# A change to a kernel

A Trainium2 kernel in raw Bass. Each change is traced through the code before it is run; then its result is given, and at the end why.

## The inputs

From the reference program:

~~~python
D_MODEL = 1024
BATCH = 1
SEQ = 256
DEPTH = 2
GRID_W = 64
CTX_LEN = 256
N_EVEN = (DEPTH + 1) // 2
N_ODD = DEPTH // 2
N_MOD = 6
FNET_GROUPS = 4
FNET_GROUP_DIM = 128
FNET_WIDTH = FNET_GROUPS * FNET_GROUP_DIM
NA_HEADS = 8
NA_HEAD_DIM = 64
NA_WIDTH = NA_HEADS * NA_HEAD_DIM
NA_KH_MAX = 8
NA_KW = 16
EVEN_IN_WIDTH = FNET_WIDTH + 3 * NA_WIDTH
EVEN_MIX_WIDTH = FNET_WIDTH + NA_WIDTH
GQA_Q_HEADS = 12
GQA_KV_HEADS = 3
GQA_HEAD_DIM = 64
GQA_Q_WIDTH = GQA_Q_HEADS * GQA_HEAD_DIM
GQA_KV_WIDTH = GQA_KV_HEADS * GQA_HEAD_DIM
Q_BLOCK = 128
ROPE_THETA = 10000.0
S5_GROUPS = 16
S5_GROUP_DIM = 16
S5_WIDTH = S5_GROUPS * S5_GROUP_DIM
S5_STATE = 64
S5_DT_MIN = 0.001
S5_DT_MAX = 0.1
ODD_IN_WIDTH = GQA_Q_WIDTH + 2 * GQA_KV_WIDTH + S5_WIDTH
ODD_MIX_WIDTH = GQA_Q_WIDTH + S5_WIDTH
D_FF_DENSE = 2816
N_EXPERTS = 8
TOP_K = 2
D_FF_EXPERT = 3584
EPS = 1e-6
NEG_INF = -1e30
kernel_name = 'hybrid_fourier_natten_gqa_s5_moe_dit'
~~~

The reference program's inputs, by name, type and shape:

~~~text
x: float32 [1, 256, 1024]
c: float32 [1, 1024]
ctx: float32 [1, 256, 1024]
c_ctx: float32 [1024]
ev_mod_w: float32 [1, 1024, 6144]
ev_mod_b: float32 [1, 6144]
ev_norm_mix: float32 [1, 1024]
ev_norm_ffn: float32 [1, 1024]
ev_w_in: float32 [1, 1024, 2048]
ev_q_gain: float32 [1, 64]
ev_k_gain: float32 [1, 64]
ev_rpb: float32 [1, 8, 15, 31]
ev_w_out: float32 [1, 1024, 1024]
ev_ffn_w1: float32 [1, 1024, 2816]
ev_ffn_w3: float32 [1, 1024, 2816]
ev_ffn_w2: float32 [1, 2816, 1024]
od_mod_w: float32 [1, 1024, 6144]
od_mod_b: float32 [1, 6144]
od_norm_mix: float32 [1, 1024]
od_norm_ffn: float32 [1, 1024]
od_w_in: float32 [1, 1024, 1408]
od_q_gain: float32 [1, 64]
od_k_gain: float32 [1, 64]
od_s5_a_re: float32 [1, 2, 16, 64]
od_s5_a_im: float32 [1, 2, 16, 64]
od_s5_log_step: float32 [1, 2, 16]
od_s5_b_re: float32 [1, 2, 16, 64, 16]
od_s5_b_im: float32 [1, 2, 16, 64, 16]
od_s5_c_re: float32 [1, 2, 16, 16, 64]
od_s5_c_im: float32 [1, 2, 16, 16, 64]
od_s5_d: float32 [1, 256]
od_s5_glu_w: float32 [1, 256, 256]
od_s5_glu_b: float32 [1, 256]
od_w_out: float32 [1, 1024, 1024]
od_router_w: float32 [1, 1024, 8]
od_router_b: float32 [1, 8]
od_exp_w1: float32 [1, 8, 1024, 3584]
od_exp_w3: float32 [1, 8, 1024, 3584]
od_exp_w2: float32 [1, 8, 3584, 1024]
~~~

## The kernel

This version passes the check below. Parts that the changes do not touch are left out, as marked.

~~~python
from contextlib import ExitStack
import numpy as np
import concourse.bass as bass
from concourse import mybir
F32 = mybir.dt.float32
F32R = mybir.dt.float32r
I32 = mybir.dt.int32
ALU = mybir.AluOpType
ACT = mybir.ActivationFunctionType
AX = mybir.AxisListType.X
P = 128
D = 1024
DC = D // P
# ... lines 14 to 17 left out
HD = 64
NA_HEADS, NA_KW, NA_DR = 8, 16, 15
ROWS = SEQ // GRID_W
QH, KVH = 12, 3
S5_GROUPS, S5_DIM, S5_STATE = 16, 16, 64
PAIRS = S5_GROUPS // 2
UNITS = 2 * PAIRS
# ... lines 25 to 28 left out
EPS = 1e-6
RPB_PAD = 127
RING, HALVES, HALF = 3, 6, 2048
# ... lines 32 to 39 stand in the diff
GATHER_AT = 8
E_UNITS = 2 * (W13_SLOTS + W2_SLOTS)
AHEAD = 3
F_UNITS = 2 * (UP_SLOTS + DOWN_SLOTS)
PASSES = ((0, 0), (0, 1), (1, 0))
RES_FFN = 8 * len(FG)
C_ID, C_REV, C_TRI, C_ONE, C_IOTA, C_MASK, C_COS, C_SIN = 0, 128, 256, 384, 512, 640, 704, 832
C_ALL = 960
V_COND, V_NORM, V_MODB, V_ARE, V_AIM, V_STEP, V_D, V_GLUB = 0, 16, 48, 144, 160, 176, 192, 194
V_HEAD, V_RB = 196, 452
V_RW = 460
V_ALL = 524
H_EQ, H_EK, H_OQ, H_OK = range(4)
M_SH1, M_SC1, M_G1, M_SH2, M_SC2, M_G2 = range(0, 48, 8)
S_R, S_PW = 21, 22
# ... lines 55 to 57 left out
def constants():
# ... lines 59 to 68 left out
    freq = 10000.0 ** (-np.arange(HD // 4, dtype=np.float32) / np.float32(HD // 4))
# ... lines 70 to 85 left out
def build(nc, a, out, stop=99):
    ctx = ExitStack()
    with ctx:
        def sb(name, shape, dt=F32):
            return ctx.enter_context(nc.sbuf_tensor(name, shape, dt))
        def sem(name):
            return ctx.enter_context(nc.semaphore(name))
        bank = [ctx.enter_context(nc.psum_tensor(f"bank{i}", [P, 512], F32)) for i in range(8)]
# ... lines 94 to 99 left out
        X = sb("X", [P, TILES, D])
        with ExitStack() as mixing:
            def mix(name, shape, dt=F32):
                return mixing.enter_context(nc.sbuf_tensor(name, shape, dt))
            S = mix("S", [P, 6656])
            HT = mix("HT", [P, 4096])
            B = mix("B", [P, FC * TOK])
        with ExitStack() as dense:
# ... lines 108 to 113 left out
            with nc.sbuf_tensor("gTr", [P, 2, max(FG), TOK], F32R) as gTr:
# ... lines 115 to 126 left out
        vec = sb("vec", [P, V_ALL])
        silc = sb("silc", [P, DC, 2])
        mod = [sb(f"mod{i}", [P, 48, 2]) for i in range(2)]
# ... lines 130 to 132 left out
        hss = sb("hss", [P, QH])
# ... lines 134 to 136 left out
        ident = cst[:, C_ID:C_ID + P]
        rev = cst[:, C_REV:C_REV + P]
        hT = HT[:, :].rearrange("p (c t) -> p c t", c=DC)
        xn = B[:, 0:TILES * D].rearrange("p (t d) -> p t d", t=TILES)
# ... lines 141 to 147 stand in the diff
        T1 = S[:, 4096:5120].rearrange("p (b n) -> p b n", b=2)
        dft = S[:, 5120:6400]
        bias = S[:, 0:1024].rearrange("p (b n) -> p b n", b=2)
        bias_raw = B[:, 8192:9216].rearrange("p (b n) -> p b n", b=2)
        prob = S[:, 1024:2560].rearrange("p (b n) -> p b n", b=3)
        pT = S[:, 2560:4608].rearrange("p (b k q) -> p b k q", b=2, k=4)
        s5v = sb("s5v", [P, 32, UNITS])
# ... lines 155 to 162 left out
        C5 = [B[:, 9984 + 512 * i:10496 + 512 * i].rearrange("p (u n) -> p u n", u=UNITS) for i in range(2)]
        gluw = B[:, 1536:2048].rearrange("p (k n) -> p k n", k=2)
# ... lines 165 to 181 stand in the diff
        gTall = B[:, 4352:6400].rearrange("p (e t) -> p e t", e=NE)
        gpick = B[:, 6400:8448].rearrange("p (t e s) -> p t e s", t=2, e=NE)
# ... lines 184 to 187 left out
        half_landed = [sem(f"half{i}_landed") for i in range(HALVES)]
        split_hi, split_lo, unit_done = sem("split_hi"), sem("split_lo"), sem("unit_done")
# ... lines 190 to 197 stand in the diff
            sem("in_psum"), sem("in_copied"), sem("in_squared"), sem("in_summed"), sem("in_normed"), sem("head_ready"))
        qk_turned, qk_act, qk_dve = sem("qk_turned"), sem("qk_act"), sem("qk_dve")
        four_a, four_t, four_b, four_o = sem("four_a"), sem("four_t"), sem("four_b"), sem("four_o")
        bias_landed = [sem("bias0_landed"), sem("bias1_landed")]
        bias_ready, bias_used = sem("bias_ready"), sem("bias_used")
        scores, row_max, exp_done, prob_ready, prob_turned, pt_ready, o_psum, o_ready = (
            sem("scores"), sem("row_max"), sem("exp_done"), sem("prob_ready"), sem("prob_turned"),
            sem("pt_ready"), sem("o_psum"), sem("o_ready"))
        gate_psum, gate_ready = sem("gate_psum"), sem("gate_ready")
        res_psum, res_gated, res_done = sem("res_psum"), sem("res_gated"), sem("res_done")
        up_silu, g_full, g_hi, g_lo = sem("up_silu"), sem("g_full"), sem("g_hi"), sem("g_lo")
        ht_hi, ht_lo = sem("ht_hi"), sem("ht_lo")
        mean_ready, root_ready = sem("mean_ready"), sem("root_ready")
        s5_rden, s5_raw, s5_c, s5_bbar, s5_turned, s5_bt_act, s5_bt_dve = (
            sem("s5_rden"), sem("s5_raw"), sem("s5_c"), sem("s5_bbar"), sem("s5_turned"),
            sem("s5_bt_act"), sem("s5_bt_dve"))
        s5_small, s5_table, s5_bu, s5_bu_used, s5_s, s5_y = (
            sem("s5_small"), sem("s5_table"), sem("s5_bu"), sem("s5_bu_used"), sem("s5_s"), sem("s5_y"))
        y5_ready, y5_gelu, glu_landed, glu_psum, glu_sig, ssm_ready = (
            sem("y5_ready"), sem("y5_gelu"), sem("glu_landed"), sem("glu_psum"), sem("glu_sig"), sem("ssm_ready"))
        logits, top_gap, top_exp, sel_ready, ranks, flag_ready = (
            sem("logits"), sem("top_gap"), sem("top_exp"), sem("sel_ready"), sem("ranks"), sem("flag_ready"))
        pick_ready, gpick_turned, gta_act, gta_dve = (
            sem("pick_ready"), sem("gpick_turned"), sem("gta_act"), sem("gta_dve"))
        e_gather, xf_act, xf_dve, xe_hi, xe_lo, e_silu, e_gated, e_turned, heT_hi, heT_lo = (
            sem("e_gather"), sem("xf_act"), sem("xf_dve"), sem("xe_hi"), sem("xe_lo"), sem("e_silu"),
            sem("e_gated"), sem("e_turned"), sem("heT_hi"), sem("heT_lo"))
        y_act, y_dve, e_scatter, e_added, gte_ready = (
            sem("y_act"), sem("y_dve"), sem("e_scatter"), sem("e_added"), sem("gte_ready"))
        final_ready, halves_reused = sem("final_ready"), sem("halves_reused")
        out_done = sem("out_done")
        block = ctx.enter_context(nc.Block())
        def part(i, h, n=HALF):
            return (WR if i == 0 else rest)[:, h % HALVES, 0:n]
        def slot(i):
            return ring[:, 2 * (i % RING):2 * (i % RING) + 2, :].rearrange("p h n -> p (h n)")
# ... lines 234 to 247 stand in the diff
            if i < S_OUT_E:
# ... lines 249 to 258 stand in the diff
        IN_COLS = [(0, 512), (512, 256), (768, 384), (1152, 256)]
        IN_JOBS = [(n, t) for n in range(4) for t in range(LAT_TILES if n < 2 else TILES)]
        ATTN_E = 4 * NA_HEADS
        def unit_width(g):
            what = F_ORDER[g]
            return HALF if what[0] == "up" else FG[what[1]] // 2 * 512
        NORMS = [(0, M_SH1, M_SC1, 4, 0), (0, M_SH2, M_SC2, 4, 8),
                 (1, M_SH1, M_SC1, 4, 8 + RES_FFN), (1, M_SH2, M_SC2, 2, 12 + RES_FFN)]
        def XN(q):
            return xnf if q == 1 else xn
        GATES = [(0, M_G1, 2), (0, M_G2, 2), (1, M_G1, 1), (1, M_G2, 1)]
        qT, kT = hT[:, 0:4], hT[:, 4:8]
        def even_jobs():
            jobs = []
            for h in range(NA_HEADS):
                rows = slice(64 * (h % 2), 64 * (h % 2) + HD)
                for t in range(2):
                    jobs.append((qT[rows, h // 2, t * P:(t + 1) * P], kT[rows, h // 2, :], TOK,
                                 [hn[:, 3, k, h * HD:(h + 1) * HD] for k in range(4)], h % 2, h, 0))
            for h in range(NA_HEADS):
                rows = slice(64 * (h % 2), 64 * (h % 2) + HD)
                for t in range(2, 4):
                    jobs.append((qT[rows, h // 2, t * P:(t + 1) * P], kT[rows, h // 2, SEQ:], CTX,
                                 [hn[:, 3, 2 + k, h * HD:(h + 1) * HD] for k in range(2)], h % 2, h, 1))
            return jobs
        EVEN_JOBS = even_jobs()
        ODD_JOBS = [(qTo[64 * (h % 2):64 * (h % 2) + HD, h // 2, t * P:(t + 1) * P],
                     kTo[64 * (h % 2):64 * (h % 2) + HD, h // 4, :], TOK,
                     [vn[:, k, (h // 4) * HD:(h // 4 + 1) * HD] for k in range(4)], h % 2, h, 0)
# ... lines 288 to 290 left out
        def _(sp):
            def load(i, parts):
                if i >= RING:
                    sp.wait_ge(*read(i - RING))
                for k, (dst, src) in enumerate(parts):
                    sp.dma_start(dst, src).then_inc(half_landed[(2 * i + k // 2) % HALVES], 16)
            def columns(i, w, lo, n):
                dst = slot(i)[:, 0:DC * n].rearrange("p (k n) -> p k n", k=DC)
                src = w.rearrange("(k p) n -> p k n", p=P)[:, :, lo:lo + n]
                load(i, [(dst[:, k:k + 2], src[:, k:k + 2]) for k in range(0, DC, 2)])
            def up_slot(i, n):
                dst = slot(i).rearrange("p (m k n) -> p m k n", m=2, k=DC)
# ... lines 303 to 305 left out
            def down_slot(i, q, d):
                k0, ks = sum(FG[:q]), FG[q] // 2
                dst = ring[:, 2 * (i % RING):2 * (i % RING) + 2, 0:ks * 512].rearrange("p h (k n) -> p h k n", k=ks)
                src = a["ev_ffn_w2"][0].rearrange("(k p) n -> p k n", p=P)[:, :, 512 * d:512 * d + 512]
# ... lines 310 to 316 stand in the diff
                columns(S_OUT_E + n, a["ev_w_out"][0], 512 * n, 512)
# ... lines 318 to 326 stand in the diff
                columns(S_OUT_O + n, a["od_w_out"][0], 512 * n, 512)
            if stop <= 14:
                return
            def expert_half(e, n, u, wait):
                h = (2 * S_MOE + u) % HALVES
                if wait:
                    sp.wait_ge(unit_done, F_UNITS + E_UNITS * n + u - HALVES + 1)
                    sp.sem_inc(halves_reused, 1)
                if u < 2 * W13_SLOTS:
                    m, k = divmod(u, 2)
                    dst = ring[:, h, :].rearrange("p (k m n) -> p k m n", k=4, m=2)
                    for i, w in enumerate((a["od_exp_w1"], a["od_exp_w3"])):
# ... lines 339 to 341 left out
                else:
                    r0 = 2 * P * (u - 2 * W13_SLOTS)
                    for i in range(2):
                        sp.dma_start(ring[:, h, i * D:(i + 1) * D],
                                     a["od_exp_w2"][0, bass.ds(e, 1), r0 + i * P:r0 + (i + 1) * P, :]
                                     .rearrange("o p n -> p (o n)")).then_inc(half_landed[h], 16)
            def expert_weights(rnd):
                for u in range(HALVES):
# ... lines 350 to 352 left out
                with sp.Fori(0, NE - 1) as e:
                    for u in range(HALVES, E_UNITS):
                        expert_half(e, e + NE * rnd, u, True)
                    for u in range(HALVES):
                        expert_half(e + 1, e + 1 + NE * rnd, u, True)
                for u in range(HALVES, E_UNITS):
# ... lines 359 to 365 left out
                sp.wait_ge(final_ready, 2 * (t + 1))
                sp.dma_start(out[0, t * P:(t + 1) * P, :], X[:, t, :]).then_inc(out_done, 16)
# ... lines 368 to 398 stand in the diff
                for c in range(DC):
                    k = DC * q + c
                    if k >= 2:
                        pe.wait_ge(ht_act if k % 2 == 0 else ht_dve, k // 2)
                    for t in range(tiles):
                        mm = pe.transpose(bank[k % 2][:, t * P:(t + 1) * P], XN(q)[:, t, c * P:(c + 1) * P], ident)
# ... lines 405 to 408 left out
            def w_in_even():
                wait_ht(0)
                for j in range(16):
# ... lines 412 to 419 left out
                    w = slot(S_IN_E + n).rearrange("p (k n) -> p k n", k=DC)
# ... lines 421 to 477 left out
            def pe_pv(jobs, r, i):
# ... lines 479 to 483 left out
                for k in range(keys // P):
                    mm = pe.matmul(bank[5 + h % 2][64 * half:64 * half + HD, 0:SEQ], vs[k], pT[:, h % 2, k, :],
                                   start=(k == 0), stop=(k == keys // P - 1))
                mm.then_inc(o_psum, 1)
            def gate_rows(q):
                layer, m, streams = GATES[q]
                k = 2 * sum(GATES[i][2] for i in range(q))
                for s in range(streams):
                    for half in range(2):
# ... lines 493 to 496 left out
                        for j in range(4):
                            c = m + 4 * half + j
                            mm = pe.matmul(bank[7][:, j * P:(j + 1) * P],
                                           mod[layer][:, c, s:s + 1].to_broadcast([P, P]), ident,
# ... lines 501 to 503 left out
            def w_out(slot0, tiles, oTv, r0):
                for half in range(2):
                    wait_slot(pe, slot0 + half)
                    w = slot(slot0 + half).rearrange("p (k n) -> p k n", k=DC)
                    for t in range(tiles):
                        r = r0 + half * tiles + t
                        if half * tiles + t >= 4:
                            pe.wait_ge(res_gated, r - 3)
                        for c in range(DC):
                            mm = pe.matmul(bank[3 + (half * tiles + t) % 4][:, :], oTv[:, c, t * P:(t + 1) * P],
                                           w[:, c, :], start=(c == 0), stop=(c == DC - 1))
                        mm.then_inc(res_psum, 1)
# ... lines 516 to 525 stand in the diff
                            q = F_ORDER[u - 1][1]
                            pe.wait_ge(res_gated, r0 + 8 * (q + 1))
                        for f in range(2):
                            for c in range(DC):
                                for x, (i, j) in enumerate(PASSES):
                                    mm = pe.matmul(bank[2 * m + f][:, :], w[i][:, c, f * P:(f + 1) * P],
                                                   hTr[:, j, c, :], start=(c == 0 and x == 0),
                                                   stop=(c == DC - 1 and x == 2))
# ... lines 534 to 541 stand in the diff
                                pe.wait_ge(g_full, k0 + FG[q])
                        for k in range(ks):
                            c = ks * kh + k
                            if d == 0:
                                pe.wait_ge(g_lo, k0 + c + 1)
                            for t in range(TILES):
                                for x, (i, j) in enumerate(PASSES):
                                    mm = pe.matmul(bank[t + (4 if d == 0 else 0)][:, :],
# ... lines 550 to 556 stand in the diff
            w_in_even()
            qk_turn_even()
            if stop <= 3:
# ... lines 560 to 577 left out
            def w_in_odd():
                wait_ht(2)
                for i, (n, t) in enumerate(IN_JOBS):
                    if t == 0:
                        wait_slot(pe, S_IN_O + n)
                    if i >= 4:
                        pe.wait_ge(*((in_normed, i + 5) if i - 4 < 8 else (in_copied, i + 1)))
                    w_ = IN_COLS[n][1]
                    w = slot(S_IN_O + n)[:, 0:DC * w_].rearrange("p (k n) -> p k n", k=DC)
# ... lines 587 to 612 left out
            def s5():
                pe.wait_ge(s5_bbar, 1)
                pe.wait_ge(in_normed, 16)
                for i in range(2):
                    for g in range(4):
                        mm = pe.transpose(bank[2 + i][:, g * P:(g + 1) * P],
                                          b_bar[i][:, 4 * g:4 * g + 4, :].rearrange("p u n -> p (u n)"), ident)
                    mm.then_inc(s5_turned, 1)
# ... lines 621 to 625 left out
                for k in range(UNITS + 1):
                    if k < UNITS:
# ... lines 628 to 646 left out
                for m in range(2):
                    for k in range(2):
# ... lines 649 to 655 stand in the diff
            if stop <= 10:
                return
# ... lines 658 to 666 left out
            w_out(S_OUT_O, 2, oTo, 8 + RES_FFN)
# ... lines 668 to 672 left out
            for t in range(2):
                for c in range(DC):
                    mm = pe.matmul(bank[2][:, 8 * t:8 * t + 8], hT[:, c, t * P:(t + 1) * P],
                                   vec[:, V_RW + 8 * c:V_RW + 8 * c + 8], start=(c == 0), stop=(c == DC - 1))
# ... lines 677 to 680 left out
            for o, parts in ((0, [(tri, 0)]), (8, [(one, 0), (tri, 1)]), (16, [(one, 0), (one, 1)])):
                for k, (m, t) in enumerate(parts):
# ... lines 683 to 701 left out
            def expert(e, rnd):
# ... lines 703 to 705 left out
                for u in range(E_UNITS):
                    pe.wait_ge(split_lo, g + u + 1)
                    w = [part(i, 2 * S_MOE + u) for i in range(2)]
                    if u < 2 * W13_SLOTS:
                        m, kh = divmod(u, 2)
# ... lines 711 to 718 left out
                        mm.then_inc(unit_done, 1)
                        if kh == 1 and m >= 1:
                            turn_hidden(n, m - 1)
                    else:
# ... lines 723 to 731 left out
                        mm.then_inc(unit_done, 1)
# ... lines 733 to 768 left out
        def _(act):
            act.dma_start(vec[:, :], a["vec"]).then_inc(vec_landed, 16)
            act.dma_start(cst[:, :], a["cst"]).then_inc(cst_landed, 16)
# ... lines 772 to 775 left out
            act.activation(silc[:, :, :], vec[:, V_COND:V_COND + 16].rearrange("p (k s) -> p k s", s=2),
                           ACT.Silu).then_inc(cond_ready, 1)
# ... lines 778 to 782 left out
            def squares(q):
                tiles, before = NORMS[q][3:5]
                if q == 0:
                    act.wait_ge(x_landed, 32)
                else:
                    act.wait_ge(res_done, before)
# ... lines 789 to 792 left out
            def modulate(q):
                layer, sh, sc = NORMS[q][0:3]
# ... lines 795 to 812 left out
            for j in range(16):
# ... lines 814 to 817 left out
                else:
                    if j - 4 >= 2:
                        act.wait_ge(in_summed, j - 5)
                    act.activation(sq[:, j % 2, :], bank[4 + j % 4][:, :], ACT.Square).then_inc(in_squared, 1)
# ... lines 822 to 853 left out
            def gate_rows(q):
                layer, m, streams = GATES[q]
                k = 2 * sum(GATES[i][2] for i in range(q))
                if q:
                    act.wait_ge(res_gated, [0, 8, 8 + RES_FFN, 12 + RES_FFN][q])
# ... lines 859 to 866 left out
                        k += 1
            attention(EVEN_JOBS, 0)
# ... lines 869 to 890 stand in the diff
                if m == 0:
                    act.wait_ge(unit_done, u + 1)
# ... lines 893 to 896 left out
                else:
                    for f in range(2):
                        act.wait_ge(g_full, 2 * n + f + 1)
                        act.activation(gTr[:, 0, (2 * n + f) % max(FG), :], gf[:, f, :], ACT.Copy).then_inc(g_hi, 1)
# ... lines 901 to 907 stand in the diff
            modulate(2)
            for i, (n, t) in enumerate(IN_JOBS):
                act.wait_ge(in_psum, 16 + i + 1)
                ps = bank[4 + i % 4]
                if n == 3:
                    act.activation(un[:, t, :], ps[:, 0:256], ACT.Copy).then_inc(in_copied, 1)
                    continue
                w_ = (512, 256, 192)[n]
                if i < 2:
# ... lines 917 to 923 stand in the diff
            for j in range(8, 18, 2):
                act.wait_ge(qk_turned, j + 1)
# ... lines 926 to 931 left out
            act.wait_ge(s5_turned, 1)
# ... lines 933 to 936 left out
            for m in range(2):
                ins = act.activation(y5[:, m, :], bank[6][:, m * SEQ:(m + 1) * SEQ], ACT.Sigmoid,
                                     bias=vec[:, V_GLUB + m:V_GLUB + m + 1])
# ... lines 940 to 953 left out
            def tasks(n, u, rnd):
                g = F_UNITS + E_UNITS * n
                if u < 2 * W13_SLOTS and u % 2 == 1:
                    m = u // 2
                    act.wait_ge(unit_done, g + u + 1)
# ... lines 959 to 965 left out
                if u == E_UNITS - 1:
                    act.wait_ge(unit_done, g + E_UNITS)
# ... lines 968 to 981 left out
            def split_unit(n, u):
                h = 2 * S_MOE + u
                act.wait_ge(half_landed[h % HALVES], 32 * (h // HALVES + 1) + n * (32 * E_UNITS // HALVES))
                act.wait_ge(unit_done, F_UNITS + E_UNITS * n + u - HALVES + 1)
                act.activation(part(0, h), ring[:, h % HALVES, :], ACT.Copy).then_inc(split_hi, 1)
            def expert(n, rnd, last):
                for u in range(1, E_UNITS):
                    if u + AHEAD < E_UNITS:
                        split_unit(n, u + AHEAD)
                    elif not last:
                        split_unit(n + 1, u + AHEAD - E_UNITS)
                    tasks(n, u, rnd)
                if not last:
                    split_unit(n + 1, AHEAD)
            def experts(rnd):
# ... lines 997 to 1001 left out
                for u in range(AHEAD + 1):
# ... lines 1003 to 1012 left out
        def _(dve):
            steps = [0]
            def step(ins):
                steps[0] += 1
                ins.then_inc(dve_step, 1)
                dve.wait_ge(dve_step, steps[0])
            roots = [0]
            def rsqrt_mean(o, sums, n):
                roots[0] += 1
# ... lines 1022 to 1036 stand in the diff
                    step(dve.tensor_scalar(coef[:, q], mod[layer][:, sc:sc + DC, :], 1.0, None, ALU.add))
                    dve.tensor_tensor(coef[:, q], coef[:, q], gain.unsqueeze(2).to_broadcast([P, DC, 2]),
                                      ALU.mult).then_inc(coef_ready, 1)
                dve.wait_ge(coef_ready, 2 * layer + 2)
            def normed(q):
                tiles = NORMS[q][3]
                dve.wait_ge(square_sum, sum(NORMS[i][3] for i in range(q + 1)))
# ... lines 1044 to 1047 left out
            def modulate(q):
                layer, sh = NORMS[q][0:2]
                for c in range(1, DC, 2):
# ... lines 1051 to 1054 left out
                    for s in range(NORMS[q][3] // 2):
                        ins = dve.tensor_scalar(dst[:, s * SEQ:(s + 1) * SEQ], bank[1][:, s * SEQ:(s + 1) * SEQ],
                                                coef[:, q, c, s:s + 1], mod[layer][:, sh + c, s:s + 1],
# ... lines 1058 to 1063 left out
            def gated_sum(half_tiles, r0, banks, buf, gate, wait):
                dve.wait_ge(gate_ready, wait)
                for k, (half, t) in enumerate(half_tiles):
                    r = r0 + k
                    if buf is tmp:
                        dve.wait_ge(res_psum, (r if r < 8 else r - RES_FFN) + 1)
                    if r >= 2:
                        dve.wait_ge(res_done, r - 1)
                    dve.tensor_tensor(buf[:, r % 2, :], bank[banks[k]][:, :],
                                      gate[:, t // 2, half * 512:(half + 1) * 512], ALU.mult).then_inc(res_gated, 1)
            dve.wait_ge(vec_landed, 16)
            are, aim = vec[:, V_ARE:V_ARE + 16], vec[:, V_AIM:V_AIM + 16]
            dve.tensor_tensor(s5v[:, 1, :], are, are, ALU.mult)
            step(dve.tensor_tensor(s5v[:, 2, :], aim, aim, ALU.mult))
            step(dve.tensor_tensor(s5v[:, 1, :], s5v[:, 1, :], s5v[:, 2, :], ALU.add))
            dve.reciprocal(s5v[:, 1, :], s5v[:, 1, :]).then_inc(s5_rden, 1)
            for hg in (H_EQ, H_OQ):
# ... lines 1081 to 1087 stand in the diff
            for j in range(4, 12):
                n, t = divmod(j, 4)
                dve.wait_ge(in_squared, j - 3)
                dve.tensor_reduce(hss[:, 0:8], sq[:, j % 2, :].rearrange("p (h d) -> p h d", d=HD), AX,
                                  ALU.add).then_inc(in_summed, 1)
                dve.wait_ge(in_summed, j - 3)
                rsqrt_mean(hss[:, 0:8], hss[:, 0:8], HD)
                dve.tensor_tensor(hn[:, n, t, :].rearrange("p (h d) -> p h d", d=HD),
                                  bank[4 + j % 4][:, :].rearrange("p (h d) -> p h d", d=HD),
                                  hss[:, 0:8].unsqueeze(2).to_broadcast([P, 8, HD]), ALU.mult).then_inc(in_normed, 1)
# ... lines 1098 to 1109 left out
            def attention(jobs, j0, oTv, c0):
                n = len(jobs)
                for r in range(n + 2):
                    i = j0 + r
                    if r < n:
# ... lines 1115 to 1124 left out
                        dve.tensor_reduce(nmax[:, i % 4:i % 4 + 1], sc[:, 0:keys], AX, ALU.max,
# ... lines 1126 to 1135 left out
            def head_out(jobs, hr, h, oTv, c0):
                half, head, s = jobs[2 * hr][4:7]
                dve.wait_ge(o_psum, h + 1)
                dve.tensor_copy(oTv[64 * half:64 * half + HD, c0 + head // 2, s * SEQ:(s + 1) * SEQ],
                                bank[5 + h % 2][64 * half:64 * half + HD, 0:SEQ]).then_inc(o_ready, 1)
# ... lines 1141 to 1145 left out
            normed(1)
            modulate(1)
# ... lines 1148 to 1154 stand in the diff
            for g in range(AHEAD):
                split(g)
            for u, what in enumerate(F_ORDER):
                if u + AHEAD < F_UNITS:
                    split(u + AHEAD)
                if what[0] == "up" and what[2] == 1:
                    n = what[1]
                    dve.wait_ge(unit_done, u + 1)
# ... lines 1163 to 1167 left out
                    for f in range(2):
                        c = (2 * n + f) % max(FG)
# ... lines 1170 to 1175 stand in the diff
                    gated_sum([(d, t) for t in range(4)], 8 + 8 * q + 4 * d, [4, 5, 6, 7] if d == 0 else [0, 1, 2, 3],
                              tmpf, GF, 8)
# ... lines 1178 to 1184 stand in the diff
            for i, (n, t) in enumerate(IN_JOBS[:8]):
# ... lines 1186 to 1192 stand in the diff
                dst = (kn[:, t, :, 0, :] if n == 2 else
                       qn[:, t, 512 * n:512 * n + w_].rearrange("p (h d) -> p h d", d=HD))
                dve.tensor_tensor(dst, bank[4 + i % 4][:, 0:w_].rearrange("p (h d) -> p h d", d=HD),
                                  hss[:, 0:heads].unsqueeze(2).to_broadcast([P, heads, HD]),
# ... lines 1197 to 1205 left out
            dve.wait_ge(s5_turned, 2)
            dve.tensor_copy(BT[1], bank[3][:, :]).then_inc(s5_bt_dve, 1)
            for k in range(UNITS):
# ... lines 1209 to 1239 left out
            dve.wait_ge(s5_y, UNITS)
# ... lines 1241 to 1292 left out
            def tasks(n, u, rnd):
# ... lines 1294 to 1305 left out
                if u == E_UNITS - 1:
                    dve.wait_ge(unit_done, g + E_UNITS)
# ... lines 1308 to 1377 left out
        def _(pool):
            steps = [0]
            def step(ins):
                steps[0] += 1
                ins.then_inc(pool_step, 1)
                pool.wait_ge(pool_step, steps[0])
            def residual(half_tiles, r0, buf):
                for k, (half, t) in enumerate(half_tiles):
                    r = r0 + k
                    pool.wait_ge(res_gated, r + 1)
                    x = X[:, t, half * 512:(half + 1) * 512]
                    pool.tensor_tensor(x, x, buf[:, r % 2, :], ALU.add).then_inc(res_done, 1)
            def cmul(o, x, y, t):
                pool.tensor_tensor(t[0], x[0], y[0], ALU.mult)
                pool.tensor_tensor(t[1], x[1], y[1], ALU.mult)
                pool.tensor_tensor(t[2], x[0], y[1], ALU.mult)
                step(pool.tensor_tensor(t[3], x[1], y[0], ALU.mult))
                pool.tensor_tensor(o[0], t[0], t[1], ALU.subtract)
                step(pool.tensor_tensor(o[1], t[2], t[3], ALU.add))
            def V(i, n=1):
                return s5v[:, i:i + n, :].rearrange("p a u -> p (a u)")
# ... lines 1399 to 1449 left out
            for j in range(8):
# ... lines 1451 to 1454 left out
                pool.tensor_tensor(v, v, vec[:, V_HEAD + hg * HD:V_HEAD + (hg + 1) * HD].unsqueeze(1)
                                   .to_broadcast([P, 8, HD]), ALU.mult).then_inc(head_ready, 1)
            if stop <= 3:
                return
            def load_bias(h):
                for t in range(2):
                    for q in range(2):
                        row = 2 * t + q
# ... lines 1463 to 1467 left out
            for h in range(NA_HEADS):
# ... lines 1469 to 1477 left out
                pool.tensor_tensor(b, raw[:, :, ::-1], cst[:, C_MASK:C_MASK + GRID_W].unsqueeze(1)
                                   .to_broadcast([P, 2 * ROWS, GRID_W]), ALU.add).then_inc(bias_ready, 1)
# ... lines 1480 to 1485 left out
            for q in range(len(FG)):
# ... lines 1487 to 1490 left out
            cf = [V(5 + i).unsqueeze(2).to_broadcast([P, UNITS, 32]) for i in range(2)]
            for i, (x, y, op) in enumerate(((0, 1, ALU.subtract), (1, 0, ALU.add))):
                pool.tensor_tensor(b_bar[i], b_raw[x], cf[0], ALU.mult)
                step(pool.tensor_tensor(b_tmp, b_raw[y], cf[1], ALU.mult))
                ins = pool.tensor_tensor(b_bar[i], b_bar[i], b_tmp, op)
# ... lines 1496 to 1501 stand in the diff
                v = (kn[:, t, :, 0, :] if n == 2 else
                     qn[:, t, 512 * n:512 * n + heads * HD].rearrange("p (h d) -> p h d", d=HD))
                hg = H_OK if n == 2 else H_OQ
                def over_heads(x, w=HD):
                    return x.unsqueeze(1).to_broadcast([P, heads, w])
                ins = pool.tensor_tensor(v, v, over_heads(vec[:, V_HEAD + hg * HD:V_HEAD + (hg + 1) * HD]), ALU.mult)
                if t < LAT_TILES:
                    step(ins)
                    cos = cst[:, C_COS + t * HD:C_COS + (t + 1) * HD]
                    sin = cst[:, C_SIN + t * HD:C_SIN + (t + 1) * HD]
                    r = rope_t[:, 0:heads * HD].rearrange("p (h d) -> p h d", d=HD)
                    pool.tensor_tensor(r[:, :, 0::2], v[:, :, 1::2], over_heads(sin[:, 0::2], HD // 2), ALU.mult)
                    step(pool.tensor_tensor(r[:, :, 1::2], v[:, :, 0::2], over_heads(sin[:, 1::2], HD // 2), ALU.mult))
# ... lines 1515 to 1517 left out
                    step(ins)
                    ins = pool.tensor_copy(kn[:, t, :, 1, :], kn[:, t, :, 0, :])
# ... lines 1520 to 1540 stand in the diff
                h = [x[:, u, :].unsqueeze(2).to_broadcast([P, 32, 16]) for x in hi]
                l = [x[:, u, :].unsqueeze(1).to_broadcast([P, 32, 16]) for x in lo]
                o = [turn[:, k % 2, i, :].rearrange("p (a b) -> p a b", a=32) for i in range(2)]
# ... lines 1544 to 1555 left out
            residual([(half, t) for half in range(2) for t in range(2)], 8 + RES_FFN, tmp)
# ... lines 1557 to 1597 left out
    for part, s in enumerate(("re", "im")):
# ... lines 1599 to 1620 left out
~~~

## The check

Each version is built for the chip and then run in the instruction-level simulator with its race detector on. The run must end, and the outputs must be finite and agree with the reference within bounds. A version can fail by a data race, a semaphore race, a deadlock, NaN or inf, wrong values, a read of memory that it has not written, or a refusal by the build. The simulator fills memory that was never written with NaN and refuses most reads of bytes that still belong to an earlier tile.

## Change 1, to the kernel above

~~~diff
--- before.py
+++ after.py
@@ -32,8 +32,7 @@
 FG = [6, 6, 6, 4]
 UP_SLOTS, DOWN_SLOTS = FC // 2, 2 * len(FG)
 S_IN_E, S_OUT_E, S_FFN = 12, 16, 18
-S_MOD = [0, S_FFN + UP_SLOTS + DOWN_SLOTS]
-S_IN_O = S_MOD[1] + 12
+S_IN_O = S_FFN + UP_SLOTS + DOWN_SLOTS + 12
 S_OUT_O = S_IN_O + 4
 S_MOE = S_OUT_O + 2
 W13_SLOTS, W2_SLOTS = EC // 2, EC // 4
@@ -141,7 +140,6 @@
         hn = B[:, 0:4 * TOK * 4].rearrange("p (n t c) -> p n t c", n=4, t=TILES)
         oT = B[:, 2048:2048 + DC * TOK].rearrange("p (c t) -> p c t", c=DC)
         G = S[:, 0:2 * D].rearrange("p (s d) -> p s d", s=2)
-        mrow = S[:, 4096:5120].rearrange("p (b n) -> p b n", b=2)
         sq = S[:, 2048:3072].rearrange("p (b n) -> p b n", b=2)
         tmp = S[:, 2048:3072].rearrange("p (b n) -> p b n", b=2)
         sil, gf = hf[:, 0:2, :], hf[:, 2:4, :]
@@ -165,17 +163,18 @@
         qTo = HT[:, 0:1536].rearrange("p (c t) -> p c t", c=6)
         kTo = HT[:, 1536:3072].rearrange("p (c t) -> p c t", c=KVH)
         s_out = HT[:, 3072:4096].rearrange("p (b i t) -> p b i t", b=2, i=2)
-        rope_t = S[:, 3072:3584]
-        b_raw = [S[:, 5120 + 512 * i:5632 + 512 * i].rearrange("p (u n) -> p u n", u=UNITS) for i in range(2)]
-        b_bar = [S[:, 512 * i:512 * i + 512].rearrange("p (u n) -> p u n", u=UNITS) for i in range(2)]
-        lo = [S[:, 256 * i:256 * i + 256].rearrange("p (u n) -> p u n", u=UNITS) for i in range(2)]
-        hi = [S[:, 512 + 512 * i:1024 + 512 * i].rearrange("p (u n) -> p u n", u=UNITS) for i in range(2)]
+        sqo = S[:, 1536:2560].rearrange("p (b n) -> p b n", b=2)
+        rope_t = S[:, 2560:3072]
+        b_raw = [S[:, 5632 + 512 * i:6144 + 512 * i].rearrange("p (u n) -> p u n", u=UNITS) for i in range(2)]
+        b_bar = [S[:, 4608 + 512 * i:5120 + 512 * i].rearrange("p (u n) -> p u n", u=UNITS) for i in range(2)]
+        lo = [S[:, 1024 + 256 * i:1280 + 256 * i].rearrange("p (u n) -> p u n", u=UNITS) for i in range(2)]
+        hi = [S[:, 512 * i:512 + 512 * i].rearrange("p (u n) -> p u n", u=UNITS) for i in range(2)]
         turn = S[:, 1536:3584].rearrange("p (b i t) -> p b i t", b=2, i=2)
         pt = [S[:, 3584 + 512 * i:4096 + 512 * i] for i in range(2)]
         z = [S[:, 4608 + 512 * i:5120 + 512 * i] for i in range(2)]
         vt = [S[:, 5632 + 512 * i:6144 + 512 * i] for i in range(2)]
-        b_tmp = S[:, 3584:4096].rearrange("p (u n) -> p u n", u=UNITS)
-        p4 = [S[:, 1536 + 256 * i:1792 + 256 * i] for i in range(4)]
+        b_tmp = S[:, 3072:3584].rearrange("p (u n) -> p u n", u=UNITS)
+        p4 = [S[:, 3584 + 256 * i:3840 + 256 * i] for i in range(4)]
         y5 = S[:, 5632:6144].rearrange("p (c t) -> p c t", c=2)
         y5s = S[:, 6144:6656].rearrange("p (c t) -> p c t", c=2)
         pick = B[:, 2048:4352].rearrange("p (t e s) -> p t e s", t=2, e=NE + 1)
@@ -190,8 +189,8 @@
         vec_landed, cst_landed, x_landed, dft_landed = (
             sem("vec_landed"), sem("cst_landed"), sem("x_landed"), sem("dft_landed"))
         dve_step, act_step, pool_step = sem("dve_step"), sem("act_step"), sem("pool_step")
-        cond_ready, mod_psum, mod_row, mod_turned, mod_ready = (
-            sem("cond_ready"), sem("mod_psum"), sem("mod_row"), sem("mod_turned"), sem("mod_ready"))
+        cond_ready, mod_psum, mod_ready = (
+            sem("cond_ready"), sem("mod_psum"), sem("mod_ready"))
         coef_ready, square_sum, xn_ready, xn_turned, ht_act, ht_dve = (
             sem("coef_ready"), sem("square_sum"), sem("xn_ready"), sem("xn_turned"), sem("ht_act"), sem("ht_dve"))
         in_psum, in_copied, in_squared, in_summed, in_normed, head_ready = (
@@ -234,14 +233,18 @@
         def wait_slot(eng, i):
             for h in (2 * i, 2 * i + 1):
                 eng.wait_ge(half_landed[h % HALVES], 32 * (h // HALVES + 1))
-        F_ORDER, F_SLOTS = [], []
-        for q, ks in enumerate(FG):
-            for n in range(sum(FG[:q]) // 2, sum(FG[:q + 1]) // 2):
-                F_SLOTS.append(("up", n))
-                F_ORDER += [("up", n, m) for m in range(2)]
-            for d in range(2):
-                F_SLOTS.append(("down", q, d))
-                F_ORDER += [("down", q, d, kh) for kh in range(2)]
+        F_SLOTS, F_ORDER, F_HALF, F_MODS, mods = [], [], [], {}, 0
+        for q in range(len(FG)):
+            ups = [("up", n) for n in range(sum(FG[:q]) // 2, sum(FG[:q + 1]) // 2)]
+            for j, what in enumerate(ups + [("down", q, d) for d in range(2)]):
+                F_HALF += [2 * (S_FFN + len(F_SLOTS)) + h for h in range(2)]
+                F_ORDER += [what + (h,) for h in range(2)]
+                F_SLOTS.append(what)
+                for k in range((j < len(ups)) + (j == len(ups) - 1) * (3 - len(ups))):
+                    F_MODS.setdefault(len(F_ORDER), []).append(mods)
+                    F_SLOTS.append(("mod", mods))
+                    mods += 1
+        S_MOD = [list(range(12)), [S_FFN + i for i, what in enumerate(F_SLOTS) if what[0] == "mod"]]
         def read(i):
             if i < S_IN_E:
                 return mod_psum, i + 1
@@ -249,10 +252,10 @@
                 return in_psum, 4 * (i - S_IN_E + 1)
             if i < S_FFN:
                 return res_psum, 4 * (i - S_OUT_E + 1)
-            if i < S_MOD[1]:
-                return unit_done, 2 * (i - S_FFN + 1)
+            if i in S_MOD[1]:
+                return mod_psum, 12 + S_MOD[1].index(i) + 1
             if i < S_IN_O:
-                return mod_psum, 12 + i - S_MOD[1] + 1
+                return unit_done, F_HALF.index(2 * i + 1) + 1
             if i < S_OUT_O:
                 return in_psum, 16 + [2, 4, 8, 12][i - S_IN_O]
             return res_psum, 8 + 2 * (i - S_OUT_O + 1)
@@ -310,7 +313,7 @@
                 load(i, [(dst[:, h, k:e], src[:, k0 + ks * h + k:k0 + ks * h + e])
                          for h in range(2) for k, e in ((0, 1), (1, ks))])
             for n in range(12):
-                columns(S_MOD[0] + n, a["ev_mod_w"][0], 512 * n, 512)
+                columns(n, a["ev_mod_w"][0], 512 * n, 512)
             for n in range(4):
                 columns(S_IN_E + n, a["ev_w_in"][0], 512 * n, 512)
             for n in range(2):
@@ -318,9 +321,10 @@
             if stop <= 6:
                 return
             for j, what in enumerate(F_SLOTS):
-                (up_slot if what[0] == "up" else down_slot)(S_FFN + j, *what[1:])
-            for n in range(12):
-                columns(S_MOD[1] + n, a["od_mod_w"][0], 512 * n, 512)
+                if what[0] == "mod":
+                    columns(S_FFN + j, a["od_mod_w"][0], 512 * what[1], 512)
+                else:
+                    (up_slot if what[0] == "up" else down_slot)(S_FFN + j, *what[1:])
             for n, (lo_, w_) in enumerate(IN_COLS):
                 columns(S_IN_O + n, a["od_w_in"][0], lo_, w_)
             for n in range(2):
@@ -368,31 +372,15 @@
             sp.wait_ge(out_done, 16 * LAT_TILES)
         @block.tensor
         def _(pe):
-            def modulation(layer):
-                if layer == 0:
-                    pe.wait_ge(cond_ready, 1)
-                    pe.wait_ge(cst_landed, 16)
-                else:
-                    pe.wait_ge(res_gated, 8 + RES_FFN - 4)
-                for n in range(13):
-                    k = 12 * layer + n
-                    if n < 12:
-                        wait_slot(pe, S_MOD[layer] + n)
-                        if k >= 2:
-                            pe.wait_ge(mod_row, k - 1)
-                        w = slot(S_MOD[layer] + n).rearrange("p (k n) -> p k n", k=DC)
-                        for c in range(DC):
-                            mm = pe.matmul(bank[4 * layer + k % 2][0:2, :], silc[:, c, :], w[:, c, :],
-                                           start=(c == 0), stop=(c == DC - 1))
-                        mm.then_inc(mod_psum, 1)
-                    if n >= 1:
-                        pe.wait_ge(mod_row, k)
-                        for j in range(4):
-                            col = 8 * (n - 1) + 2 * j
-                            mm = pe.transpose(bank[4 * layer + 2][:, col:col + 2], mrow[0:2, (k - 1) % 2, j * P:(j + 1) * P],
-                                              ident[0:2, 0:2])
-                        if n == 12:
-                            mm.then_inc(mod_turned, 1)
+            def modulation(layer, n):
+                wait_slot(pe, S_MOD[layer][n])
+                w = slot(S_MOD[layer][n]).rearrange("p (k n) -> p k n", k=DC)
+                for j in range(4):
+                    col = 8 * n + 2 * j
+                    for c in range(DC):
+                        mm = pe.matmul(bank[2 + 2 * layer][:, col:col + 2], w[:, c, j * P:(j + 1) * P], silc[:, c, :],
+                                       start=(c == 0), stop=(c == DC - 1))
+                mm.then_inc(mod_psum, 1)
             def norm_turn(q):
                 tiles = NORMS[q][3]
                 pe.wait_ge(xn_ready, sum(NORMS[i][3] for i in range(q + 1)))
@@ -516,10 +504,14 @@
             def dense_swiglu(r0):
                 pe.wait_ge(ht_lo, DC)
                 for u, what in enumerate(F_ORDER):
+                    for n in F_MODS.get(u, ()):
+                        if n % 3 == 0:
+                            pe.wait_ge(res_gated, r0 + max(8 * (n // 3) - 4, 0))
+                        modulation(1, n)
                     pe.wait_ge(split_lo, u + 1)
                     if what[0] == "up":
                         n, m = what[1:]
-                        w = [part(i, 2 * S_FFN + u).rearrange("p (k n) -> p k n", k=DC) for i in range(2)]
+                        w = [part(i, F_HALF[u]).rearrange("p (k n) -> p k n", k=DC) for i in range(2)]
                         if n:
                             pe.wait_ge(up_silu if m == 0 else g_full, 2 * n)
                         if u and F_ORDER[u - 1][0] == "down":
@@ -534,8 +526,10 @@
                     else:
                         q, d, kh = what[1:]
                         k0, ks = sum(FG[:q]), FG[q] // 2
-                        w = [part(i, 2 * S_FFN + u, ks * 512).rearrange("p (k n) -> p k n", k=ks) for i in range(2)]
+                        w = [part(i, F_HALF[u], ks * 512).rearrange("p (k n) -> p k n", k=ks) for i in range(2)]
                         if kh == 0:
+                            if d == 0:
+                                pe.wait_ge(mod_ready, 1 + q + 1)
                             if d == 0 and q:
                                 pe.wait_ge(res_gated, r0 + 8 * q - 4)
                             if d == 1:
@@ -550,7 +544,10 @@
                                                    gTr[:, i, c, t * P:(t + 1) * P], w[j][:, k, :],
                                                    start=(c == 0 and x == 0), stop=(c == FG[q] - 1 and x == 2))
                     mm.then_inc(unit_done, 1)
-            modulation(0)
+            pe.wait_ge(cond_ready, 1)
+            for n in range(12):
+                modulation(0, n)
+            pe.wait_ge(cst_landed, 16)
             if stop <= 1:
                 return
             norm_turn(0)
@@ -649,7 +646,6 @@
                         mm = pe.matmul(bank[6][:, m * SEQ:(m + 1) * SEQ], gluw[:, k, m * P:(m + 1) * P], y5s[:, k, :],
                                        start=(k == 0), stop=(k == 1))
                 mm.then_inc(glu_psum, 1)
-            modulation(1)
             norm_turn(2)
             w_in_odd()
             turn_odd()
@@ -869,22 +865,24 @@
             if stop <= 4:
                 return
             gate_rows(0)
-            def split(g, h):
+            def split(g):
+                h = F_HALF[g]
                 act.wait_ge(half_landed[h % HALVES], 32 * (h // HALVES + 1))
-                if g >= HALVES:
-                    act.wait_ge(unit_done, g - HALVES + 1)
+                before = [i for i in range(g) if (F_HALF[i] - h) % HALVES == 0]
+                if before:
+                    act.wait_ge(unit_done, before[-1] + 1)
                 n = unit_width(g)
                 act.activation(part(0, h, n), ring[:, h % HALVES, 0:n], ACT.Copy).then_inc(split_hi, 1)
             squares(1)
             modulate(1)
             gate_rows(1)
             for g in range(AHEAD):
-                split(g, 2 * S_FFN + g)
+                split(g)
             if stop <= 6:
                 return
             for u, what in enumerate(F_ORDER):
                 if u + AHEAD < F_UNITS:
-                    split(u + AHEAD, 2 * S_FFN + u + AHEAD)
+                    split(u + AHEAD)
                 if what[0] == "down":
                     continue
                 n, m = what[1:]
@@ -901,7 +899,7 @@
             if stop <= 8:
                 return
             squares(2)
-            act.dma_start(S[:, 5120:6144].rearrange("p (i n) -> p i n", i=2),
+            act.dma_start(S[:, 5632:6656].rearrange("p (i n) -> p i n", i=2),
                           a["s5b"].rearrange("i p n -> p i n")).then_inc(s5_raw, 16)
             act.dma_start(B[:, 9984:11008].rearrange("p (i n) -> p i n", i=2),
                           a["s5c"].rearrange("i p n -> p i n")).then_inc(s5_raw, 16)
@@ -917,7 +915,7 @@
                     act.wait_ge(in_summed, 8)
                 else:
                     act.wait_ge(in_summed, 8 + i - 1)
-                act.activation(sq[:, i % 2, 0:w_], ps[:, 0:w_], ACT.Square).then_inc(in_squared, 1)
+                act.activation(sqo[:, i % 2, 0:w_], ps[:, 0:w_], ACT.Square).then_inc(in_squared, 1)
                 if n == 2:
                     act.activation(vn[:, t, :], ps[:, 192:384], ACT.Copy).then_inc(in_copied, 1)
                 root(hss[:, 0:w_ // HD])
@@ -1022,15 +1020,14 @@
                 dve.tensor_scalar(o, sums, 1.0 / n, EPS, ALU.mult, ALU.add).then_inc(mean_ready, 1)
                 dve.wait_ge(root_ready, roots[0])
                 step(dve.reciprocal(o, o))
-            def modulation(layer):
-                for n in range(12):
-                    k = 12 * layer + n
-                    dve.wait_ge(mod_psum, k + 1)
-                    dve.tensor_copy(mrow[0:2, k % 2, :], bank[4 * layer + k % 2][0:2, :]).then_inc(mod_row, 1)
-                dve.wait_ge(mod_turned, layer + 1)
-                b = vec[:, V_MODB + 48 * layer:V_MODB + 48 * layer + 48]
-                step(dve.tensor_tensor(mod[layer][:, :, :], bank[4 * layer + 2][:, 0:96].rearrange("p (c s) -> p c s", s=2),
-                                       b.unsqueeze(2).to_broadcast([P, 48, 2]), ALU.add))
+            def modulated(layer, n0, n1):
+                dve.wait_ge(mod_psum, 12 * layer + n1)
+                b = vec[:, V_MODB + 48 * layer + 4 * n0:V_MODB + 48 * layer + 4 * n1]
+                dve.tensor_tensor(mod[layer][:, 4 * n0:4 * n1, :],
+                                  bank[2 + 2 * layer][:, 8 * n0:8 * n1].rearrange("p (c s) -> p c s", s=2),
+                                  b.unsqueeze(2).to_broadcast([P, 4 * (n1 - n0), 2]), ALU.add).then_inc(mod_ready, 1)
+            def coefficients(layer):
+                dve.wait_ge(mod_ready, (1, 1 + len(FG))[layer])
                 for q in (2 * layer, 2 * layer + 1):
                     sc = NORMS[q][2]
                     gain = vec[:, V_NORM + DC * q:V_NORM + DC * q + DC]
@@ -1081,7 +1078,8 @@
                 g = vec[:, V_HEAD + hg * HD:V_HEAD + (hg + 1) * HD]
                 step(dve.tensor_scalar(g, g, HD ** -0.5, None, ALU.mult))
             normed(0)
-            modulation(0)
+            modulated(0, 0, 12)
+            coefficients(0)
             if stop <= 1:
                 return
             modulate(0)
@@ -1148,7 +1146,7 @@
             if stop <= 6:
                 return
             def split(g):
-                h, n = 2 * S_FFN + g, unit_width(g)
+                h, n = F_HALF[g], unit_width(g)
                 dve.wait_ge(split_hi, g + 1)
                 dve.tensor_tensor(part(1, h, n), ring[:, h % HALVES, 0:n], part(0, h, n).bitcast(F32),
                                   ALU.subtract).then_inc(split_lo, 1)
@@ -1170,6 +1168,11 @@
                         dve.wait_ge(g_hi, 2 * n + f + 1)
                         dve.tensor_tensor(gTr[:, 1, c, :], gf[:, f, :], gTr[:, 0, c, :].bitcast(F32),
                                           ALU.subtract).then_inc(g_lo, 1)
+                if what[0] == "up" and F_ORDER[u + 1][0] == "down":
+                    q = F_ORDER[u + 1][1]
+                    modulated(1, 3 * q, 3 * q + 3)
+                    if q == len(FG) - 1:
+                        coefficients(1)
                 if what[0] == "down" and what[3] == 1:
                     q, d = what[1:3]
                     dve.wait_ge(unit_done, u + 1)
@@ -1178,7 +1181,6 @@
             if stop <= 8:
                 return
             normed(2)
-            modulation(1)
             dve.wait_ge(s5_raw, 32)
             dve.tensor_scalar(C5[1], C5[1], -1.0, None, ALU.mult).then_inc(s5_c, 1)
             modulate(2)
@@ -1186,7 +1188,7 @@
                 heads = (8, 4, 3)[n]
                 w_ = heads * HD
                 dve.wait_ge(in_squared, 8 + i + 1)
-                dve.tensor_reduce(hss[:, 0:heads], sq[:, i % 2, 0:w_].rearrange("p (h d) -> p h d", d=HD), AX,
+                dve.tensor_reduce(hss[:, 0:heads], sqo[:, i % 2, 0:w_].rearrange("p (h d) -> p h d", d=HD), AX,
                                   ALU.add).then_inc(in_summed, 1)
                 dve.wait_ge(in_summed, 8 + i + 1)
                 rsqrt_mean(hss[:, 0:heads], hss[:, 0:heads], HD)
@@ -1496,6 +1498,20 @@
                 if i == 0:
                     step(ins)
             ins.then_inc(s5_bbar, 1)
+            def powers(tab, m, n, row):
+                pw = [V(row + i).unsqueeze(2).to_broadcast([P, UNITS, m]) for i in range(2)]
+                t = [x[:, 0:UNITS * m].rearrange("p (u n) -> p u n", u=UNITS) for x in p4]
+                cmul([x[:, :, m:2 * m] for x in tab], [x[:, :, 0:m] for x in tab], pw, t)
+            for tab in (lo, hi):
+                for i in range(2):
+                    step(pool.memset(tab[i][:, :, 0:1], 1.0 - i))
+            for k in range(9):
+                row = S_PW
+                tab, m = (lo, 1 << k) if k < 4 else (hi, 1 << (k - 4))
+                powers(tab, m, 2 * m, row)
+                if k < 8:
+                    cmul((V(S_PW), V(S_PW + 1)), (V(S_PW), V(S_PW + 1)), (V(S_PW), V(S_PW + 1)),
+                         [V(11), V(12), V(13), V(14)])
             for i, (n, t) in enumerate(IN_JOBS[:8]):
                 heads = (8, 4, 3)[n]
                 pool.wait_ge(in_normed, 8 + i + 1)
@@ -1520,21 +1536,6 @@
                 ins.then_inc(head_ready, 1)
             if stop <= 10:
                 return
-            pool.wait_ge(s5_turned, 2)
-            def powers(tab, m, n, row):
-                pw = [V(row + i).unsqueeze(2).to_broadcast([P, UNITS, m]) for i in range(2)]
-                t = [x[:, 0:UNITS * m].rearrange("p (u n) -> p u n", u=UNITS) for x in p4]
-                cmul([x[:, :, m:2 * m] for x in tab], [x[:, :, 0:m] for x in tab], pw, t)
-            for tab in (lo, hi):
-                for i in range(2):
-                    step(pool.memset(tab[i][:, :, 0:1], 1.0 - i))
-            for k in range(9):
-                row = S_PW
-                tab, m = (lo, 1 << k) if k < 4 else (hi, 1 << (k - 4))
-                powers(tab, m, 2 * m, row)
-                if k < 8:
-                    cmul((V(S_PW), V(S_PW + 1)), (V(S_PW), V(S_PW + 1)), (V(S_PW), V(S_PW + 1)),
-                         [V(11), V(12), V(13), V(14)])
             for k in range(UNITS):
                 j, d = divmod(k, 2)
                 u = PAIRS * d + j
~~~

### Trace

1. The diff, in order.
 - Constants: `S_MOD` list goes; `S_IN_O` keeps its value, 18 + 19 + 12 = 49 (`UP_SLOTS` = 11, `DOWN_SLOTS` = 8).
 - Views: `mrow` removed; `sqo`, `rope_t`, `b_raw`, `b_bar`, `lo`, `hi`, `b_tmp`, `p4` placed anew in S.
 - Semaphores: `mod_row`, `mod_turned` removed; `mod_ready` gets new use.
 - `F_ORDER`, `F_SLOTS`, `F_HALF`, `F_MODS`, `S_MOD`, `read`: the layer 1 modulation slots are interleaved with the dense slots.
 - SP: loads follow `F_SLOTS`.
 - PE: `modulation(layer, n)` writes [128, 2] columns of bank 2 or bank 4; `dense_swiglu` calls it and waits for `mod_ready`.
 - ACT: `split` uses `F_HALF`; S5 load address; `sqo`.
 - DVE: `modulated` and `coefficients`; `split` through `F_HALF`; calls inside the dense loop.
 - Pool: the power tables are built before the odd heads.

2. Layer 0 modulation. Lhs `w[:, c, j*P:(j+1)*P]` is [128, 128], rhs `silc[:, c, :]` is [128, 2], output is [128, 2] of bank 2 at columns 8n + 2j. The last column is 8·11 + 6 + 2 = 96, inside a bank. Each group finishes its eight matmuls before the next start flag clears the bank's bits, and finished data stays, as the Trainium skill's PSUM page says of `first_mm`. PE issues 12 increments, DVE's `modulated(0, 0, 12)` waits for `mod_psum` 12, and `cond_ready` covers `silc`. The first transpose using `ident` comes after `pe.wait_ge(cst_landed, 16)`. `mod_ready` reaches 1 and `coefficients(0)` waits for 1. Sound.

3. Slot tables. Groups 0 to 2 have three ups, so each up is followed by one mod: up, mod, up, mod, up, mod, down, down, which is 8 slots and 10 units. Group 3 has two ups. At j = 0 the inner range is 1; at j = 1 it is 1 + (3 − 2) = 2. Its slots are:
 - F slot 24: up 9, units 30, 31
 - 25: mod 9
 - 26: up 10, units 32, 33
 - 27: mod 10
 - 28: mod 11
 - 29: down (3,0), units 34, 35
 - 30: down (3,1), units 36, 37.
 That gives 31 slots, 38 units and 12 mods, and 18 + 31 = 49 = `S_IN_O`. The tables are consistent.

4. Does bank 4 collide with the down products? Up units use banks 0 to 3, down d = 0 uses 4 to 7. Mod 3q waits for `res_gated` r0 + 8q − 4, which is the fourth gated tile of the previous group's d = 0 half; mod 0 waits for r0. For q = 1 that is r0 + 4, the last read of banks 4 to 7 from group 0. After mod 3q + 2 DVE waits for `mod_psum` 12 + 3q + 3, reads bank 4 and increments `mod_ready` to q + 2. PE waits for `mod_ready` 1 + q + 1 before the d = 0 start. Every crossing on bank 4 is closed by one of these two waits.

5. Ring reuse, first group. Can a split three units ahead starve? ACT iteration 0 (up 0, m = 0) runs `split(3)`, the second half of F slot 2, loaded first-time after the read of the slot three before it, F slot −1, the last w_out slot. Closed. Iteration 1 runs `split(4)`, F slot 4, needing `read` of F slot 1, mod 0. PE does mod 0 after unit 1, which waits only for `split_lo` 2 since n = 0. Mod 0 waits for its own slot and r0. No loop.

6. A middle trip, group 1: up 3 at F slot 8 (units 10, 11), a mod at 9, up 4 at 10 (12, 13), a mod at 11, up 5 at 12 (14, 15), a mod at 13, downs at 14 and 15. ACT iteration 11 runs `split(14)`, F slot 12, needing mod slot 9. PE reaches that mod after unit 11, which waits for `g_full` 6 from n = 2; DVE produced that back in iteration 5. No loop. Iteration 13 runs `split(16)`, F slot 14, needing slot 11, a mod after unit 13. Unit 13 (n = 4, m = 1) waits for `g_full` 8, from DVE iteration 11, whose own `split(14)` needs only the mod at slot 9. This group runs.

7. Group 3, where two mods stand together. ACT iteration 31 (up 9, m = 1) begins with `split(u + AHEAD)`, that is `split(34)`. `F_HALF[34]` = 2·(18 + 29) = 94, so it waits for `half_landed[4]` ≥ 32·(15 + 1) = 512. Load 47 gives the sixteenth 32 on that half (slots 2, 5, ..., 47), so an older load cannot satisfy it.

8. Who lets load 47 go? `sp.wait_ge(*read(i - RING))` with i = 47 gives `read(44)`. Slot 44 is F slot 26, up 10, not in `S_MOD[1]` (25, 27, 28 are the mods), so it returns `unit_done, F_HALF.index(89) + 1` = 34. That means unit 33 complete.

9. What does PE unit 33 need? It is up n = 10, m = 1: `pe.wait_ge(up_silu if m == 0 else g_full, 2 * n)` gives `g_full` ≥ 20. ACT's `act.wait_ge(g_full, 2 * n + f + 1)` fixes the count at two per n, so 20 means n = 9 finished. Its increments belong to the DVE branch for `what[2] == 1`, which is iteration 31; the exact lines 1163 to 1167 are left out, yet that branch begins with `dve.wait_ge(unit_done, u + 1)` and follows the split.

10. Can DVE iteration 31 reach that branch? Its first statement is `split(u + AHEAD)`, again `split(34)`, with `dve.wait_ge(split_hi, g + 1)` = 35. The 35th `split_hi` is ACT's `split(34)` from step 7. The ring is closed: ACT waits for load 47, SP waits for `unit_done` 34, PE unit 33 waits for `g_full` 20, DVE waits for `split_hi` 35, which is ACT's. Each wait precedes the needed increment in its engine's own stream.

11. Could PE pass otherwise? Unit 32 (m = 0) waits for `up_silu` 20, produced at ACT iteration 30, so `unit_done` gets to 33. Unit 33 stays held by `g_full` at 18. Nothing else increments `unit_done` in this span. With one mod between slots, unit 34 would need only a mod slot; the second adjacent mod pushes it to exactly RING slots past up 10.

12. The remaining places. `sqo` 1536:2560, `rope_t` 2560:3072, `b_tmp` 3072:3584, `p4` 3584:4608, `b_bar` 4608:5632 and `b_raw` 5632:6656 are disjoint; `lo` and `hi` fill 0:1536. The tables are built after the odd S5 loads, which ACT issues after the dense loop, so any trouble there lies behind the stall.

13. Weighing: bank 4 and the slot tables hold, and the layer 0 modulation runs. The cycle at units 31 to 34 occurs on every schedule and before the Pool and odd-layer changes. The forecast is a hang in the dense layer's last group.

Verdict before the run: it deadlocks (chance of passing: 4 in 100).

### Result

The version deadlocked.

~~~text
DeadlockException: Deadlock detected!
simulate(): machine quiescent with 53 timeline(s) still parked — deadlock:
  core 0 I-12252: parked on SemWait { wait: SyncWait { sync_type: semaphore, id: 153, ant_name: Some("res_gated"), wait_mode: sem_ge_imm, wait_value: Some(33), wait_reg: None }, receive_overhead_ns: 35 }
  core 0 I-285: parked on SemWait { wait: SyncWait { sync_type: semaphore, id: 108, ant_name: Some("unit_done"), wait_mode: sem_ge_imm, wait_value: Some(34), wait_reg: None }, receive_overhead_ns: 0 }
  core 0 I-4673: parked on SemWait { wait: SyncWait { sync_type: semaphore, id: 156, ant_name: Some("g_full"), wait_mode: sem_ge_imm, wait_value: Some(20), wait_reg: None }, receive_overhead_ns: 29 }
[cut]
~~~

## Trying a fix

Steps 7 to 10 found it: `unit_done` 34 is the SP wait for load 47, `g_full` 20 is PE's unit 33; `res_gated` 33 is likely Pool's. The adjacent mods must be parted. Mod 9 can stand after down (2,1): its bank 4 wait is met by then.

~~~diff
--- before.py
+++ after.py
@@ -241,5 +241,5 @@
                 F_ORDER += [what + (h,) for h in range(2)]
                 F_SLOTS.append(what)
-                for k in range((j < len(ups)) + (j == len(ups) - 1) * (3 - len(ups))):
+                for k in range(int(j < len(ups) or (j > len(ups) and q == len(FG) - 2))):
                     F_MODS.setdefault(len(F_ORDER), []).append(mods)
                     F_SLOTS.append(("mod", mods))
~~~

Group 3 becomes mod 9, up 9, mod 10, up 10, mod 11. Load 45 then waits for mod 9 and load 47 for mod 10, neither of which needs the iteration whose split asks for the load. Totals stay 31 slots, 38 units and 12 mods. Mod 9 waits for `res_gated` 28, gated in DVE iteration 27. The main risk is a fault in the S views or the earlier Pool tables, partly behind left-out lines, which the stall may have hidden. Chance of passing: 81 in 100.

The patched version passed the check.

The pass confirms that the cycle is gone; the patched version was not run on a chip. The patch cures the fault and keeps the interleaving. Two corrections: "must be parted" is too strong, since what closes this cycle is that slot 44 is up 10; and "is met by then" is not assured: PE can reach mod 9 before DVE iteration 27 gates that tile. It then waits, in no cycle. `res_gated` 33 as Pool's rests on a reading, marked likely.

## Why change 1 failed

The rule comes from the code: SP refills a slot only after `read(i - RING)`, and RING is 3, so what stands three slots earlier has to finish without help from work that ACT or DVE issues after the split of the new slot. In the original kernel down (3,0) followed up 10 directly and reused the slot of down (2,1). The cycle consists of the program's own semaphore waits, so a chip would hang too (not run).

The trace in hindsight. Steps 7 to 10 decided it: load 47, its half and count, and the waits of SP, PE, DVE and ACT all recount. Step 11 rightly names the second adjacent mod as what puts the down slot RING slots past up 10.

Step 9 rests partly on left-out lines for where `g_full` is raised; the parked wait agrees. The stall in the last group bears out that the earlier groups run, as steps 5 and 6 argued for the first two. The Pool regions of step 12 lie behind the stall, so the failing run tells nothing of them; the patched version keeps them and passed in the simulator.

To carry over. When slots of another kind are interleaved into a ring that is split ahead of use, check for each slot that the one RING places earlier can be finished without work that the splitting engines issue after that split. Do it for the short last group too, where the spacing differs.
